# A change to a kernel

A Trainium2 kernel in raw Bass. Each change is traced through the code before it is run; then its result is given, and at the end why.

## The inputs

From the reference program:

~~~python
D_MODEL = 1024
BATCH = 1
SEQ = 128
DEPTH = 2
DEC_BATCH = 1
DEC_SEQ = 512
PAST_LEN = 128
GRID_W = 64
N_MIXERS = 2
N_MLA = (DEPTH + 1) // 2
N_CONV = DEPTH // 2
N_HEADS = 8
Q_LORA = 512
KV_LORA = 256
QK_NOPE = 128
QK_ROPE = 64
QK_DIM = QK_NOPE + QK_ROPE
V_DIM = 128
ROPE_THETA = 10000.0
CONV_WIDTH = 31
CONV_PAD = (CONV_WIDTH - 1) // 2
D_FF = ((8 * D_MODEL // 3 + 255) // 256) * 256
Q_BLOCK = 128
EPS = 1e-6
kernel_name = "hybrid_mla_conformer_diffusion_step"
_drawn_inputs = setup_inputs
def setup_inputs(seed: int = 0) -> dict:
    key = jax.random.key(seed)
    ks = iter(jax.random.split(key, 64))
    f32 = jnp.float32
    def w(shape, fan_in, mult=1.0):
        return jax.random.normal(next(ks), shape, f32) * (mult * fan_in ** -0.5)
    def gain(shape):
        return 1.0 + 0.02 * jax.random.normal(next(ks), shape, f32)
    def bias(shape):
        return 0.01 * jax.random.normal(next(ks), shape, f32)
    D = D_MODEL
    return {
        "x_prompt": jax.random.normal(next(ks), (BATCH, SEQ, D), f32),
        "x_sample": jax.random.normal(next(ks), (DEC_BATCH, DEC_SEQ, D), f32),
        "cache_ckv": jax.random.normal(next(ks), (DEC_BATCH, N_MLA, PAST_LEN, KV_LORA), f32),
        "cache_kpe": jax.random.normal(next(ks), (DEC_BATCH, N_MLA, PAST_LEN, QK_ROPE), f32),
        "c": jax.random.normal(next(ks), (DEC_BATCH, D), f32),
        "c_ctx": jax.random.normal(next(ks), (D,), f32),
        "w_mod": w((DEPTH, D, 6 * D), D, 0.5),
        "b_mod": bias((DEPTH, 6 * D)),
        "norm_mix": gain((DEPTH, D)),
        "norm_ffn": gain((DEPTH, D)),
        "mla_w_dq": w((N_MLA, D, Q_LORA), D),
        "mla_q_norm": gain((N_MLA, Q_LORA)),
        "mla_w_uq": w((N_MLA, Q_LORA, N_HEADS * QK_DIM), Q_LORA),
        "mla_w_dkv": w((N_MLA, D, KV_LORA + QK_ROPE), D),
        "mla_kv_norm": gain((N_MLA, KV_LORA)),
        "mla_w_ukv": w((N_MLA, KV_LORA, N_HEADS * (QK_NOPE + V_DIM)), KV_LORA),
        "mla_q_hnorm": gain((N_MLA, QK_DIM)),
        "mla_k_hnorm": gain((N_MLA, QK_DIM)),
        "mla_w_o": w((N_MLA, N_HEADS * V_DIM, D), N_HEADS * V_DIM),
        "conv_w_pw1": w((N_CONV, D, 2 * D), D),
        "conv_b_pw1": bias((N_CONV, 2 * D)),
        "conv_w_dw": w((N_CONV, CONV_WIDTH, D), CONV_WIDTH),
        "conv_b_dw": bias((N_CONV, D)),
        "conv_ln_g": gain((N_CONV, D)),
        "conv_ln_b": bias((N_CONV, D)),
        "conv_w_pw2": w((N_CONV, D, D), D),
        "conv_b_pw2": bias((N_CONV, D)),
        "ffn_w_gate": w((DEPTH, D, D_FF), D),
        "ffn_w_up": w((DEPTH, D, D_FF), D),
        "ffn_w_down": w((DEPTH, D_FF, D), D_FF),
    }
def setup_inputs(seed=0):
    import zlib
    import numpy as np
    out = dict(_drawn_inputs(seed))
    spreads = {}
    factors = {'cache_ckv': 6.065,
     'cache_kpe': 8.0,
     'b_mod': 4.171,
     'norm_mix': 2.968,
     'norm_ffn': 6.611,
     'mla_q_norm': 8.0,
     'mla_kv_norm': 2.949,
     'mla_q_hnorm': 8.0,
     'mla_k_hnorm': 8.0,
     'conv_b_pw1': 64.0,
     'conv_b_dw': 52.423,
     'conv_ln_g': 64.0,
     'conv_ln_b': 64.0,
     'conv_b_pw2': 64.0}
    for name, (base, spread) in spreads.items():
        noise = np.random.default_rng([zlib.crc32(name.encode()), seed]).standard_normal(out[name].shape)
        drawn = base * np.exp(spread * noise) if base else spread * noise
        out[name] = __import__('jax').numpy.asarray(drawn.astype(out[name].dtype))
    for name, factor in factors.items():
        out[name] = (out[name] * factor).astype(out[name].dtype)
    return out
~~~

## The kernel

This version passes the check below. Parts that the changes do not touch are left out, as marked.

~~~python
from contextlib import ExitStack
import numpy as np
import concourse.bass as bass
from concourse import mybir
P = 128
F32 = mybir.dt.float32
F32R = mybir.dt.float32r
I32 = mybir.dt.int32
ALU = mybir.AluOpType
ACT = mybir.ActivationFunctionType
CTX, LAT = 128, 512
TOK = CTX + LAT
PAST = 128
KEYS = CTX + PAST + LAT
D = 1024
KT = D // P
HALF = TOK // 2
HEADS, NOPE, ROPE, VD = 8, 128, 64, 128
QK = NOPE + ROPE
QL, KVL = 512, 256
QLT, KVT = QL // P, KVL // P
FF = 2816
FT = FF // P
TAPS, PAD = 31, 15
GRID_W = 64
THETA = 10000.0
EPS = 1e-6
RUN = CTX + PAD + LAT
GPW = RUN + 2 * PAD + 3
PE_TAPS = (11, 8, 7, 7, 7, 7, 10, 19)
ACT_TAPS = 3
TAPS_BEHIND = 12
TAP0 = tuple(sum(PE_TAPS[:i]) for i in range(KT))
CHALF = (RUN + 1) // 2
DIAG_SLOTS = 15
QT = TOK // P
NKT = KEYS // P
DOWN_K = ((6, 6, 6, 4), (6, 6, 6, 4))
HW = TOK + 4
SHIFTS = HALF + 2
FIRST_ACTS = (0, 3)
FIRST_SCALED = (0, 4)
HID_SLOTS = 8
HID_ROOM = 10
UNIT = 2048
BLOCK = 512
RING = 2 * UNIT // BLOCK
# ... lines 48 to 54 stand in the diff
V1 = {"b_mod": 0, "norm_mix": 96, "norm_ffn": 112}
V2, NV2 = {}, 0
for _n, _w in (("q_norm", 4), ("kv_norm", 2), ("b_pw1", 16), ("b_dw", 8), ("ln_g", 8), ("ln_b", 8),
               ("b_pw2", 8), ("c", 8), ("c_ctx", 8), ("gq", 1), ("gk", 1), ("gq_pe", 1), ("gk_pe", 1)):
    V2[_n] = NV2
    NV2 += _w
def rope_tables():
    t = np.arange(LAT)
    ax = ROPE // 2
    inv = (1.0 / (THETA ** (np.arange(0, ax, 2, dtype=np.float32) / np.float32(ax)))).astype(np.float32)
    ar = (t // GRID_W).astype(np.float32)[:, None] * inv[None, :]
    ac = (t % GRID_W).astype(np.float32)[:, None] * inv[None, :]
    cos = np.concatenate([np.cos(ar), np.cos(ar), np.cos(ac), np.cos(ac)], axis=1).T
    sin = np.concatenate([np.sin(ar), np.sin(ar), np.sin(ac), np.sin(ac)], axis=1).T
    rot = np.zeros((P, P), np.float32)
    q = ROPE // 4
    for b in range(0, P, ROPE // 2):
        for i in range(q):
            rot[b + q + i, b + i] = -1.0
            rot[b + i, b + q + i] = 1.0
    return (np.concatenate([cos, cos]).astype(np.float32), np.concatenate([sin, sin]).astype(np.float32), rot)
COLG = 32
GROUPS = P // COLG
N_ROWS = 6
ROW_SLOTS = 4
RB_STEP = 0
GLU_RB_STEP = KT - 1
EARLY_DIAGS = 8
FIRST_DIAGS = 6
SHIFT_DIAGS = 12
MIDWAY = 4
FIRST_BG = 5
LOW_BY_DMA = 2
SUM_BY_DMA = 6
SHIFT_TAP = 6
CENTRE_BY_DMA = 2
EARLY = 2
N_HALF = 2 * (12 - FIRST_BG)
MOD_SLOTS = 4
HOLD = 12
PE_HALVES = {(0, 4): 0, (0, 6): 1, (0, 8): 2, (0, 10): 3, (0, 12): 4, (0, 14): 5, (0, 16): 9, (0, 18): 10, (0, 20): 11,
             (1, 4): 12, (1, 6): 13}
PE_ORDER = list(PE_HALVES.values())
PART_AFTER = (8, 14, 20)
PARTS = (6, 7, 8)
PE_BEFORE = (2, 5, 8, 9)
BG_SLOTS = 6
BG_AT = ((), (0, 1), (2,), (3,), (4,), (5,), (6,), (7,))
def bg_half(l, kind, a):
    return PE_HALVES.get((l, a)) if kind == "gate" else None
def bg_turn(l, kind, a):
    return PE_HALVES.get((l, a)) if kind == "up" else None
def bg_part(l, kind, a):
    return PART_AFTER.index(a) if l == 0 and a in PART_AFTER and kind == "up" else None
LAST_DOWN = (1, len(DOWN_K[1]) - 1)
N_VEC = 18
Y_GROUPS = ((0, 4), (4, 7), (7, 8))
def tile_order():
    o = [("x", t) for t in range(QT)] + ["vec"]
    o += [("stat", "mix0"), ("turn", "mix0"), ("rb", "mix0"), ("mrow", 0), ("mods", 0), ("mrow", 1), ("mods", 1)]
# ... lines 115 to 118 left out
    for h in range(HEADS):
        more = h + 1 < HEADS
        rows = h < N_ROWS
# ... lines 122 to 130 left out
        o += [("pt", h, t) for t in range(3, QT)] + [("ma", h, 0)] * (rows and h > 0)
        o += [("o", h, 0)]
        o += [("o", h, 1), ("o", h, 2)]
        if more:
            last = [("rk", h + 1)] + [("ma", h, 1)] * rows
            o += [("v", h + 1)] + (last[::-1] if h % 2 else last)
    o += [("wo", m) for m in range(KT)]
    def ffn(l):
        r = [("stat", f"ffn{l}"), ("gate", l, 0), ("rb", f"ffn{l}"), ("gate", l, 1), ("up", l, 0), ("up", l, 1)]
        for kind, a, _ in ffn_steps(l):
            if kind == "pair":
                r += [("gate", l, a), ("gate", l, a + 1), ("up", l, a), ("up", l, a + 1)] if a else []
            else:
                r += [("down", l, a, 0)]
                for m in range(1, KT):
                    r += ([("y", m - 1)] if (l, a) == LAST_DOWN else []) + [("down", l, a, m)]
# ... lines 147 to 151 left out
    o += [("srow", "ln"), ("stat", "ln"), ("turn", "ln"), "mu", ("rb", "ln")] + [("pw2", m) for m in range(KT)] + ffn(1)
    o += [("y", KT - 1)]
    return {n: i for i, n in enumerate(o)}
def ffn_steps(l):
    steps, f = [], 0
    for c, n in enumerate(DOWN_K[l]):
        end = sum(DOWN_K[l][:c + 1])
# ... lines 159 to 161 left out
        steps.append(("down", c, end - n))
    return steps
def program(nc, x_prompt, x_sample, cache_ckv, cache_kpe, c, c_ctx, w_mod, b_mod, norm_mix, norm_ffn,
# ... lines 165 to 171 left out
    with ctx:
# ... lines 173 to 293 left out
        EYE = small("EYE", [P, P])
# ... lines 295 to 327 left out
        PS = ctx.enter_context(nc.psum_tensor("PS", [P, 8, 512], F32))
# ... lines 329 to 345 left out
        def tile2(name):
            s = T[name] % 4
            return PS[:, 2 * s:2 * s + 2, :]
# ... lines 349 to 389 left out
        def ffn_units(l):
            for kind, a, f0 in ffn_steps(l):
                if kind == "pair":
                    units.append((("gate", l, a), *full(KT, w_gate[l], a * P)))
                    units.append((("up", l, a), *full(KT, w_up[l], a * P)))
                else:
                    n = DOWN_K[l][a]
                    for m in range(0, KT, 2):
                        units.append((("down", l, a, m), *full(n, w_down[l][f0 * P:(f0 + n) * P], m * P)))
        ffn_units(0)
        for i in range(KT):
            g = [(lambda r, j=j: r.rearrange("p (k n) -> p k n", k=KT)[:, :, j * P:(j + 1) * P],
                  cols(w_pw1[0], j * D + i * P, P)) for j in range(2)]
            units.append((("glu", i), UNIT, g))
        for m in range(0, KT, 2):
            units.append((("pw2", m), *full(KT, w_pw2[0], m * P)))
        ffn_units(1)
        U = {u[0]: i for i, u in enumerate(units)}
        landed = []
        count = [0, 0]
        for i, u in enumerate(units):
            count[i % 2] += 16 * len(u[2])
            landed.append(count[i % 2])
        LAST = {"dq": lambda n: ("dq", n[1] + 1), "dkv": lambda n: ("dkv", min(n[1] + 1, KVT)),
                "head": lambda n: ("vt" if n[1] else "qn", n[1]), "wo": lambda n: ("wo", n[1] + 1),
                "gate": lambda n: ("gate", n[1], n[2] + 1), "up": lambda n: ("up", n[1], n[2] + 1),
                "down": lambda n: ("down", n[1], n[2], n[3] + 1), "glu": lambda n: ("b", n[1]),
                "pw2": lambda n: ("pw2", n[1] + 1)}
        unit_last = [LAST[u[0][0]](u[0]) for u in units]
        TWO_PART = ("ck", "ffn0", "ffn1")
        NORMS, DIAGS, nsum, ndiag = {}, {}, 0, 0
        for n, adds in (("ck", KVT), ("cq", QLT), ("ffn0", KT), ("mix1", KT), ("mu", KT - SUM_BY_DMA), ("ffn1", KT)):
            nsum += adds - 1
            NORMS[n] = nsum
        for n in ["mix0", "ck"] + [("rk", h) for h in range(HEADS)] + ["ffn0", "mix1", "ln", "ffn1"]:
            DIAGS[n] = ndiag
            ndiag += 2 if isinstance(n, tuple) or n in TWO_PART else QT
        SQ_BASE, nsq = {}, 0
        for n, tiles in (("mix0", QT), ("ck", KVT), ("cq", QLT), ("ffn0", KT), ("mix1", KT), ("ln", KT - 1), ("ffn1", KT)):
            SQ_BASE[n] = nsq
            nsq += tiles
        FIRST = {"ffn0": 0, "mix1": 1, "ffn1": 2}
        APPLY = {"mix0": 0, "ffn0": 1, "mix1": 2, "ln": 3, "ffn1": 4}
        moved = [U[("glu", LOW_BY_DMA)] <= u < U[("glu", LOW_BY_DMA)] + KT for u in range(len(units))]
        RING_AT = [U[("up", l, FAST_FROM)] for l in range(2)]
        RING_END = [U[("glu", 0)], len(units)]
        def ringed(u):
            return any(a <= u < b for a, b in zip(RING_AT, RING_END))
        def layer(u):
            return 0 if u < RING_END[0] else 1
        def fast(u):
            return ringed(u) and units[u][0][0] in ("gate", "up")
        BLK, FASTN, GATES, UPS, nblk = {}, {}, {}, {}, 0
        for u in range(len(units)):
            if not ringed(u):
                continue
            BLK[u] = nblk
            nblk += FAST if fast(u) else units[u][1] // BLOCK
            if fast(u):
                FASTN[u] = len(FASTN)
# ... lines 450 to 462 stand in the diff
            first = BLK[RING_AT[layer(block_unit[b])]]
            return max((a for a in range(first, b) if slot[a] == slot[b]), default=None)
        def unit_freed(eng, u):
            if RING_END[0] <= u < RING_END[0] + 2:
                block_used(eng, max(b for b in range(BLK[RING_AT[1]]) if slot[b] // (RING // 2) == u % 2))
            elif u >= 2:
                filled(eng, unit_last[u - 2])
        def plain_before(u):
            return sum(not ringed(v) for v in range(u + 1))
        def low_there(eng, u):
            if ringed(u):
                eng.wait_ge(sem("block_low"), BLK[u] + (FAST if fast(u) else units[u][1] // BLOCK))
            elif moved[u]:
                eng.wait_ge(glu_low[u % 2], 16 * sum(moved[u % 2:u + 1:2]))
            else:
                eng.wait_ge(lo_done, plain_before(u) - sum(moved[:u]))
        def ring(w, b):
            return w[:].rearrange("p s (q n) -> p (s q) n", n=BLOCK)[:, slot[b], :]
        def four(ap):
            return ap.rearrange("p (k n) -> p k n", n=P)
        def block_source(b):
            u = block_unit[b]
            i = b - BLK[u]
            if not fast(u):
                return four(RAW[:, u % 2, i * BLOCK:(i + 1) * BLOCK])
            r = RAW[:, u % 2, :].rearrange("p (k n) -> p k n", k=KT)
            return (r[:, 0:HALF_K, 0:P], r[:, HALF_K:KT, 0:P], S2[:], S1[:], S3[:], S4[:], r[:, HALF_K:KT, P:2 * P])[i]
        def place_freed(eng, b):
            a = before(b)
            if a is not None:
                block_used(eng, a)
            else:
                first = RING_AT[layer(block_unit[b])]
                filled(eng, unit_last[first - 2 if slot[b] // (RING // 2) == first % 2 else first - 1])
        def block_used(eng, b):
            u = block_unit[b]
            i = b - BLK[u]
            if not fast(u):
                filled(eng, unit_last[u])
            elif i < FAST - 2:
                eng.wait_ge(sem("fast_used"), (FAST - 2) * FASTN[u] + i + 1)
            else:
                kind, l, a = units[u][0]
                filled(eng, (kind, l, a + i - (FAST - 2)))
        n_late = [0]
        block = ctx.enter_context(nc.Block())
        @block.sync
        def _(sp):
            def late(dst, src):
                sp.dma_start(dst, src).then_inc(sem("late_landed"), 16)
                n_late[0] += 16
            def load_late():
                late(ROT[:], const["rot"])
                late(TAPROWS[:], w_dw[0])
                late(CROWS[:, 0:KVL], cache_ckv[0, 0])
                for j in range(2):
                    late(CROWS[:, KVL + j * ROPE:KVL + (j + 1) * ROPE], cache_kpe[0, 0])
            def load_mods(h, part, c0, n):
                for k in range(KT):
                    w = w_mod[0, k * P:(k + 1) * P, 0:2 * D].rearrange("p (c n) -> p c n", c=2)
                    c = 512 * h + c0
                    sp.dma_start(MODS[h][k][:, :, c0:c0 + n], w[:, :, c:c + n]).then_inc(mods_landed[part][k // 2], 16)
# ... lines 525 to 655 left out
        def _(pe):
# ... lines 657 to 680 left out
            def unscaled(name, w, a, wait, between, used=None):
                ps = begin(name)
                o = [ps[:, 0, 0:HALF], ps[:, 1, 0:SHIFTS]]
                for k in range(KT):
# ... lines 685 to 688 left out
                                 k == 0, k == KT - 1)
                    if k == KT - 1:
                        ins.then_inc(mm_done, 1)
                    elif used is not None:
                        ins.then_inc(used, 1)
                    between(k)
            def product(name, w, a, kt, step, xh, xl, n=HALF, between=None):
                ps = begin(name)
                o = halves(ps, n)
                for k in range(kt):
                    wa = a + k * step
                    ins = split3(o, w[0][:, wa:wa + P], w[1][:, wa:wa + P],
                                 [(xh[:, k, i * n:(i + 1) * n], xl[:, k, i * n:(i + 1) * n]) for i in range(2)],
                                 k == 0, k == kt - 1)
                    if between is not None and k < kt - 1:
                        between(k)
                return ins
            def pair(names, w, xh, xl, wait, between=None, done=0):
                ps = [begin(n) for n in names]
                for k in range(KT):
                    wait(k)
                    for j in range(2):
                        if j == 0 and k < done:
                            continue
                        wa = k * 256 + j * P
                        ins = split3(halves(ps[j]), w[0][:, wa:wa + P], w[1][:, wa:wa + P],
                                     [(xh[:, k, i * HALF:(i + 1) * HALF], xl[:, k, i * HALF:(i + 1) * HALF]) for i in range(2)],
                                     k == (0 if j else done), k == KT - 1)
                        if k == KT - 1:
                            ins.then_inc(mm_done, 1)
                        if between is not None:
                            between(k, j)
            def weight(w, k, j):
                b, c = w[0] + k // 2, k % 2 * 256 + j * P
                return ring(WH, b)[:, c:c + P], ring(WL, b)[:, c:c + P]
            def ring_begin(name):
                u = U[name]
                assert u == n_unit[0], name
                n_unit[0] += 1
                low_there(pe, u)
                return (BLK[u],)
            def quarter_product(out, b, xh, xl, first, after=None):
                pe.wait_ge(sem("block_low"), b + 1)
                wh, wl = ring(WH, b), ring(WL, b)
                for k in range(HALF_K):
                    c = slice(k * P, (k + 1) * P)
                    mm(out, wh[:, c], xh(k), start=first and k == 0, stop=False, skip_group_check=True)
                    mm(out, wh[:, c], xl(k), start=False, stop=False, skip_group_check=True)
                    ins = mm(out, wl[:, c], xh(k), start=False, stop=k == HALF_K - 1, skip_group_check=True)
                return ins
            def fast_pair(kind, l, a):
                u = U[(kind, l, a)]
                assert u == n_unit[0], (kind, l, a)
                n_unit[0] += 1
                b, q = BLK[u], FASTN[u]
# ... lines 744 to 755 stand in the diff
                whole = lambda x: (lambda k: x[:, k, :])
                one = begin(n2)[:, 0, 0:HALF]
                quarter_product(one, b, h(HH, 0, 0), h(HL, 0, 0), True).then_inc(sem("fast_used"), 1)
                between(0)
                two = begin(n1)
                quarter_product(two[:, 0, 0:HALF], b + 1, h(HH, HALF_K, 0), h(HL, HALF_K, 0), True).then_inc(sem("fast_used"), 1)
                between(1)
                copied(1)
                spread_ready(1)
                quarter_product(one, b + 2, whole(T2H), whole(T2L), False).then_inc(sem("fast_used"), 1)
                between(2)
                spread_ready(2)
                quarter_product(two[:, 1, 0:HALF], b + 3, whole(T1H), whole(T1L), True).then_inc(sem("fast_used"), 1)
                between(3)
                copied(2)
                spread_ready(3)
                quarter_product(one, b + 4, h(HH, 0, HALF), h(HL, 0, HALF), False).then_inc(sem("fast_used"), 1)
                between(4)
                copied(3)
                quarter_product(two[:, 1, 0:HALF], b + 5, h(HH, HALF_K, HALF), h(HL, HALF_K, HALF), False).then_inc(mm_done, 1)
                between(5)
                copied(4)
                spread_ready(4)
                quarter_product(one, b + 6, whole(T4H), whole(T4L), False).then_inc(mm_done, 1)
                between(6)
            def half_rows(ps, j, step):
                for g in range(GROUPS):
                    k = GROUPS * step + g
                    i = KT * PE_ORDER.index(j) + k
                    if g == 0:
                        pe.wait_ge(sem("modb_landed"), 16 * (i + GROUPS))
                    ins = mm(ps[COLG * g:COLG * (g + 1), 1, :].rearrange("p (h c) -> p h c", h=2), SC[:, k, :], MODB[i % MOD_SLOTS], start=(step == 0), stop=(step == 1))
                ins.then_inc(sem("modb_used"), 1)
            def turn_half_rows(ps, j):
                pe.wait_ge(sem("half_turned"), PE_ORDER.index(j) + 1)
                for g in range(GROUPS):
                    ins = mm(ps[COLG * g:COLG * (g + 1), 1, 0:8], PICK[:], BGTURN[:, :, g, 0:2], start=True, stop=True)
                ins.then_inc(sem("half_summed"), 1)
            def part_sums(ps, q):
                pe.wait_ge(sem("bg_summed"), q + 1)
                for g in range(GROUPS):
                    ins = mm(ps[COLG * g:COLG * (g + 1), 1, 8:16], PICK[:], BGSUM[:, :, :, g], start=True, stop=True)
                ins.then_inc(sem("part_picked"), 1)
            def hold_clock(ps, steps):
                for _ in range(steps):
                    mm(ps[:, 1, 384:512], EYE[:], ONES[:], start=True, stop=True)
            def quarters(rows, g):
                return rows.rearrange("p (t g c) -> p t g c", g=GROUPS, c=COLG)[:, :, g, :]
            def stat(n, before=0, after=0):
                ps = begin(("stat", n))
                hold_clock(ps, before)
                pe.wait_ge(sem("sq_added"), NORMS[n])
                for g in range(GROUPS):
                    ins = mm(ps[COLG * g:COLG * (g + 1), 0, 0:QT * COLG], ONES[:, 0:COLG], quarters(SUM[:], g), start=True, stop=True)
                ins.then_inc(mm_done, 1)
# ... lines 811 to 842 left out
            def turn_sums():
                out = begin(("turn", "mix0"))
# ... lines 845 to 856 left out
            def first_rows():
                for k in range(0, KT, 2):
                    if k == KT - 2:
                        spread(("rb", "mix0"), diagn, DIAGS["mix0"])
                    if k == 0:
                        rows = begin(("mrow", 0))
                    pe.wait_ge(mods_landed[0][k // 2], 32)
                    for g in range(GROUPS):
                        i = k + g // 2
                        ins = mm(rows[COLG * g:COLG * (g + 1), 0, :], SC[:, i, :], MODS[0][i][:, g % 2, :],
                                 start=(k == 0), stop=(k == KT - 2))
                ins.then_inc(mm_done, 1)
            def later_rows(q):
                rows = begin(("mrow", 1)) if q == 0 else tile2(("mrow", 1))
                for k in range(0, KT, 2):
                    pe.wait_ge(mods_landed[1 + q][k // 2], 32)
                    for g in range(GROUPS):
                        i = k + g // 2
                        ins = mm(rows[COLG * g:COLG * (g + 1), q, 0:256], SC[:, i, :], MODS[1][i][:, g % 2, 256 * q:256 * (q + 1)],
# ... lines 876 to 957 left out
            def head_sums(h):
# ... lines 959 to 963 left out
                rows = [ps[COLG * g:COLG * (g + 1), 0, :] for g in range(GROUPS)]
                nq, nk = QT * COLG, NKT * COLG
                for g in range(GROUPS):
                    mm(rows[g][:, 0:nq], ONES[:, 0:COLG], quarters(QSQ[:], g), start=True, stop=False)
                for g in range(GROUPS):
                    mm(rows[g][:, 0:nq], ONES[lo:hi, 0:COLG], quarters(PESQ[lo:hi, :], g), start=False, stop=True)
                for g in range(GROUPS):
                    ins = mm(rows[g][:, nq:nq + nk], ONES[:, 0:COLG], quarters(KSQ[:], g), start=True, stop=True)
# ... lines 972 to 1006 left out
            def scores(h, t):
# ... lines 1008 to 1014 left out
                for part, last in ((KPH, False), (KPL, True)):
                    for o, k in zip(outs, keys):
                        ins = mm(o, QP[h % 2][:, q], part[:, k], start=False, stop=last)
                ins.then_inc(mm_done, 1)
            def turn(h, t):
# ... lines 1020 to 1079 left out
            for h in range(HEADS):
# ... lines 1081 to 1094 left out
                for t in range(3):
                    turn(h, t)
# ... lines 1097 to 1101 left out
                for t in range(3, QT):
                    turn(h, t)
# ... lines 1104 to 1127 left out
            def ffn(l):
                n = f"ffn{l}"
                w = unit_begin(("gate", l, 0))
                unscaled(("gate", l, 0), w, 0, g_wait(n), lambda k: stat(n) if k == 3 else None)
                unscaled(("gate", l, 1), w, P, g_wait(n), lambda k: spread_parts(("rb", n), DIAGS[n], QT) if k == RB_STEP else None,
                         sem("g_used"))
                for kind, a, f0 in ffn_steps(l):
                    if kind == "pair":
                        for g in ("gate", "up"):
                            if g == "gate" and a == 0:
# ... lines 1138 to 1147 left out
                    else:
                        for m in range(0, KT, 2):
                            w = ring_begin(("down", l, a, m))
                            for j in range(2):
                                ps = begin(("down", l, a, m + j))
# ... lines 1153 to 1155 left out
                                for k in range(DOWN_K[l][a]):
# ... lines 1157 to 1160 left out
                                    ins = split3(halves(ps), wh, wl,
                                                 [(HIDH[:, hs, i * HALF:(i + 1) * HALF], HIDL[:, hs, i * HALF:(i + 1) * HALF])
                                                  for i in range(2)], k == 0, k == DOWN_K[l][a] - 1)
# ... lines 1164 to 1166 left out
            def output_rows(k):
                ps = begin(("y", k))
                was_read(pe, ("down", *LAST_DOWN, k))
# ... lines 1170 to 1172 left out
            def last_output(ps, w, j, f0):
                n = DOWN_K[1][LAST_DOWN[1]]
# ... lines 1175 to 1189 left out
                was_read(pe, ("down", *LAST_DOWN, KT - 1))
# ... lines 1191 to 1238 left out
            means, rows = begin(("srow", "ln")), begin(("stat", "ln"))
            def square_sums(k):
                for g in range(GROUPS):
# ... lines 1242 to 1246 left out
                    ins = mm(rows[COLG * g:COLG * (g + 1), 0, 0:3 * P], ONES[:, 0:COLG], LNQ[m][:, halves3[g % 2]],
# ... lines 1248 to 1262 left out
            ps = begin(("turn", "ln"))
# ... lines 1264 to 1286 left out
        def _(act):
# ... lines 1288 to 1301 left out
            def round_blocks(u, upto):
                while n_block[0] < min(upto, BLK[RING_AT[1]] if layer(u) == 0 else nblk):
                    b = n_block[0]
                    v = block_unit[b]
                    i = b - BLK[v]
# ... lines 1307 to 1323 left out
            def first_copy(n, dst, j, base=None):
# ... lines 1325 to 1327 left out
                if base is None:
# ... lines 1329 to 1332 left out
            def apply(norm, l, half, between=None):
                for k in range(KT):
                    act.wait_ge(sem("t_ready"), KT * APPLY[norm] + k + 1)
                    if norm in FIRST:
                        if k < KT - 1:
                            act.wait_ge(sem("g_used"), (KT - 1) * FIRST[norm] + k + 1)
                        else:
                            filled(act, ("b", 0) if norm == "mix1" else ("gate", l, 1))
# ... lines 1341 to 1344 left out
                    if between is not None:
# ... lines 1346 to 1355 left out
            rows = lambda a: a.rearrange("(r p) -> r p", p=P)
            vector = lambda a: a.rearrange("l n -> (l n)")
            vec(ROWS2[V2["c"]:V2["c"] + KT, :], rows(vector(c)))
            vec(ROWS2[V2["c_ctx"]:V2["c_ctx"] + KT, :], rows(c_ctx))
            vec(ROWS[0:96, :], rows(vector(b_mod)))
            vec(ROWS[96:112, :], rows(vector(norm_mix)))
            vec(ROWS[112:128, :], rows(vector(norm_ffn)))
            for n, a in (("q_norm", q_norm), ("kv_norm", kv_norm), ("b_pw1", b_pw1), ("b_dw", b_dw),
                         ("ln_g", ln_g), ("ln_b", ln_b), ("b_pw2", b_pw2)):
                r = rows(vector(a))
# ... lines 1366 to 1536 left out
            def whole_tiles(l):
# ... lines 1538 to 1544 left out
                for k in range(KT):
# ... lines 1546 to 1550 left out
                    else:
                        filled(act, ("gate", l, 1))
                    A(HH[:, k, 0:TOK], HFULL[k // HALF_K][:, k % HALF_K, :], ACT.Copy).then_inc(sem("part_hi"), 1)
                    if k == 2:
                        first_copy(("gate", l, 1), ACTV[1], 1)
# ... lines 1556 to 1560 left out
            def last_spread_high(l):
                act.wait_ge(sem("tx_made"), 4 * l + 2)
                filled(act, ("gate", l, FAST_FROM + 1))
# ... lines 1564 to 1567 left out
            def first_copied(u):
                kind, l, a = units[u][0]
                if kind == "gate":
# ... lines 1571 to 1574 left out
                copied(u, 0, (ACTV if kind == "gate" else TMP)[0][:, 0:HALF], tile2((kind, l, a + 1))[:, 0, 0:HALF])
            def fast_copies(u):
                kind, l, a = units[u][0]
                q, b = FASTN[u], BLK[u]
                n1, n2 = (kind, l, a), (kind, l, a + 1)
                dst = ACTV if kind == "gate" else TMP
                ps1, ps2 = tile2(n1), tile2(n2)
# ... lines 1582 to 1588 left out
                else:
                    added(6 if kind == "gate" else 8)
                    first_copied(u)
                    round_blocks(u, b + 2 + lead)
                copied(u, 2, dst[0][:, HALF:TOK], ps2[:, 0, 0:HALF])
# ... lines 1594 to 1599 left out
                copied(u, 4, dst[1][:, HALF:TOK], ps2[:, 0, 0:HALF])
                round_blocks(u, b + 5 + lead)
                if kind == "gate":
# ... lines 1603 to 1607 left out
                    filled(act, n2)
                    A(ACTV[1][:, 0:HALF], ps2[:, 0, 0:HALF], ACT.Silu).then_inc(free_of(n2), 1)
                    round_blocks(u, b + 7 + lead)
                else:
# ... lines 1612 to 1614 left out
                    was_read(act, n2)
# ... lines 1616 to 1623 left out
            def ffn(l):
                n = f"ffn{l}"
                round_units(U[("up", l, 0)])
                first_copy(("gate", l, 0), SQ[1], 0)
# ... lines 1628 to 1630 left out
                for kind, a, f0 in ffn_steps(l):
                    if kind == "pair" and a > FAST_FROM:
                        fast_copies(U[("gate", l, a)])
                        fast_copies(U[("up", l, a)])
                    elif kind == "pair":
                        round_units(U[("gate", l, a)] + 1)
# ... lines 1637 to 1641 left out
                        else:
                            round_blocks(U[("up", l, a)], BLK[U[("up", l, a)]] + RING // 2)
                        for j in range(2 if a else 0):
# ... lines 1645 to 1647 left out
                            n = ("gate", l, a + j)
# ... lines 1649 to 1658 left out
                    else:
                        ending = l == 0 and a == len(DOWN_K[0]) - 1
                        for m in range(KT):
                            if m % 2 == 0:
                                u = U[("down", l, a, m)]
                                round_blocks(u, BLK[u] + LEAD)
                            if ending and m == MIDWAY:
                                round_units(U[("glu", 0)])
                            if ending:
                                was_read(act, ("down", l, a, m))
# ... lines 1669 to 1797 left out
        def _(dve):
# ... lines 1799 to 1816 left out
            def weight_sum(u, i):
                a11, a12, a22 = [block_source(BLK[u] + j) for j in (0, 1, 6)]
                a21 = RAW[:, u % 2, :].rearrange("p (k n) -> p k n", k=KT)[:, 0:HALF_K, P:2 * P]
                if FASTN[u]:
                    before = next(v for v in FASTN if FASTN[v] == FASTN[u] - 1)
                    dve.wait_ge(sem("block_low"), BLK[before] + (3, 2, 4, 5)[i] + 1)
# ... lines 1823 to 1829 left out
            def low_blocks(u, upto, sums=True):
                while n_block[0] < min(upto, BLK[RING_AT[1]] if layer(u) == 0 else nblk):
                    b = n_block[0]
                    v = block_unit[b]
                    i = b - BLK[v]
# ... lines 1835 to 1921 left out
            def turn_half(j, ps):
                r = PE_ORDER.index(j)
                dve.wait_ge(sem("modb_used"), 2 * (r + 1))
                if r:
                    dve.wait_ge(sem("half_summed"), r)
                V.transpose(BGTURN[:].rearrange("p i g c -> p (i g c)"), ps[:, 1, :]).then_inc(sem("half_turned"), 1)
            def read_half(j, ps):
                r = PE_ORDER.index(j)
                dve.wait_ge(sem("half_summed"), r + 1)
                l, part = divmod(FIRST_BG + j // 2, 6)
                at = 8 * part + j % 2 * 4
                src = ps[:, 1, 0:8].rearrange("p (k s) -> p k s", s=2)
                b = VT1[:, V1["b_mod"] + 48 * l + at:V1["b_mod"] + 48 * l + at + 4]
                for s in range(2):
                    ins = V.tensor_tensor(MODV[:, l, s, at:at + 4], src[:, :, s], b, ALU.add)
                link(ins)
                if j % 2:
                    mod_gains(l, part)
# ... lines 1940 to 1962 left out
            def part_read(q, ps):
                dve.wait_ge(sem("part_picked"), q + 1)
                l, part = divmod(FIRST_BG + PARTS[q] // 2, 6)
                at = 8 * part + PARTS[q] % 2 * 4
                src = ps[:, 1, 8:16].rearrange("p (s k) -> p k s", s=2)
                b = VT1[:, V1["b_mod"] + 48 * l + at:V1["b_mod"] + 48 * l + at + 4]
                for s in range(2):
                    ins = V.tensor_tensor(MODV[:, l, s, at:at + 4], src[:, :, s], b, ALU.add)
                link(ins)
# ... lines 1972 to 2004 left out
                V.tensor_tensor(HL[:, k, 0:TOK], HFULL[k // HALF_K][:, k % HALF_K, :], HH[:, k, 0:TOK].bitcast(F32),
                                ALU.subtract).then_inc(sem("h_ready"), 1)
            def whole_apply(norm_name, l, half):
                was_read(dve, ("rb", norm_name))
                scale_tile(norm_name, l, half, 0)
                scale_tile(norm_name, l, half, 1)
                for k in range(KT):
                    if k + 2 < KT:
                        scale_tile(norm_name, l, half, k + 2)
                    whole_low(k)
            def spreads(l):
                h11, h12, h21, h22 = [HFULL[i][:, :, t:t + HALF] for i in range(2) for t in (0, HALF)]
                for out, x, y, after in ((h11, h12, h11, 0), (h12, h22, h12, 0), (h22, h22, h11, 1), (h21, h21, h22, 3)):
                    if after:
                        dve.wait_ge(sem("tx_made"), 4 * l + after)
                    V.tensor_tensor(out, x, y, ALU.subtract).then_inc(sem("tx_made"), 1)
            def spread_low(l, n):
                dve.wait_ge(sem("tx_high"), 4 * l + (1, 2, 4, 3)[n - 1])
                low, x, high = ((T2L[:], HFULL[1][:, :, HALF:TOK], T2H[:]), (T1L[:], HFULL[0][:, :, 0:HALF], T1H[:]),
                                (HL[:, 0:HALF_K, HALF:TOK], HFULL[0][:, :, HALF:TOK], HH[:, 0:HALF_K, HALF:TOK]),
                                (T4L[:], HFULL[1][:, :, 0:HALF], T4H[:]))[n - 1]
                V.tensor_tensor(low, x, high.bitcast(F32), ALU.subtract).then_inc(sem("tx_low"), 1)
            def first_lows(u):
                b = BLK[u]
                low_blocks(u, b + 2, False)
                weight_sum(u, 0)
                weight_sum(u, 1)
                spread_low(layer(u), 1)
                low_blocks(u, b + 4, False)
                spread_low(layer(u), 2)
                weight_sum(u, 2)
                spread_low(layer(u), 3)
                low_blocks(u, b + 5, False)
                weight_sum(u, 3)
                low_blocks(u, b + 7, False)
                spread_low(layer(u), 4)
            def hidden_low(l, f, j):
                dve.wait_ge(sem("hid_hi"), FT * l + f + 1)
                V.tensor_tensor(HIDL[:, f % HID_SLOTS, :], TMP[j][:], HIDH[:, f % HID_SLOTS, :].bitcast(F32),
                                ALU.subtract).then_inc(sem("hid_ready"), 1)
            def fast_posts(u):
                kind, l, a = units[u][0]
                q, b = FASTN[u], BLK[u]
                n1, n2 = (kind, l, a), (kind, l, a + 1)
                up = kind == "up"
                rows, turn, part = bg_half(l, kind, a), bg_turn(l, kind, a), bg_part(l, kind, a)
                dst = TMP if up else ACTV
                ps1, ps2 = tile2(n1), tile2(n2)
                left, right = slice(0, HALF), slice(HALF, TOK)
                def gate_there(n, tile):
                    if a > FAST_FROM:
                        dve.wait_ge(sem("fast_act"), 2 * (GATES[u] - 1) + n)
                    else:
                        was_read(dve, ("gate", l, a + tile))
                lead = LEAD - (3 if u in RING_AT else 0)
                low_blocks(u, b + 1 + lead)
# ... lines 2061 to 2073 stand in the diff
                    gate_there(1, 1)
                    V.tensor_tensor(TMP[1][:, right], TMP[1][:, right], ACTV[1][:, right], ALU.mult).then_inc(sem("fast_mult"), 1)
# ... lines 2076 to 2081 stand in the diff
                    V.tensor_tensor(TMP[0][:], TMP[0][:], ACTV[0][:], ALU.mult).then_inc(sem("fast_mult"), 1)
                    filled(dve, n2)
                    was_read(dve, ("gate", l, a + 1))
# ... lines 2085 to 2092 stand in the diff
                scale_tile(norm_name, l, half, 0)
                for k in range(KT):
                    if k + 1 < KT:
                        scale_tile(norm_name, l, half, k + 1)
                    low_tile(l, half, k, k + 1 < KT)
                    if midway is not None and k == MIDWAY:
                        midway()
            def residual(n, m, l, which):
                halved = n == ("down", *LAST_DOWN, KT - 1)
                if halved:
                    dve.wait_ge(sem("down_half"), 1)
                else:
                    filled(dve, n)
                for bank, a, b, t, s in PSEGS:
                    if halved and bank:
                        ins.then_inc(sem("x_half"), 1)
                        filled(dve, n)
                    g = MODV[:, l, s, 8 * which + m:8 * which + m + 1]
                    ins = V.scalar_tensor_tensor(out=X[:, m, t:t + b - a], in0=tile2(n)[:, bank, a:b], scalar=g,
                                                 in1=X[:, m, t:t + b - a], op0=ALU.mult, op1=ALU.add)
                ins.then_inc(free_of(n), 1)
            V.memset(SC[:], 0.0).then_inc(sem("sc_zero"), 1)
            link(V.memset(KPSS[:], 0.0))
            link(V.memset(EPSV, EPS))
            V.memset(ONES[:], 1.0).then_inc(sem("ones_set"), 1)
            dve.wait_ge(sem("eye_landed"), 16)
            V.tensor_reduce(out=PICK[:], in_=EYE[:].rearrange("p (g c) -> p c g", g=GROUPS),
                            op=ALU.add, axis=mybir.AxisListType.X).then_inc(sem("pick_made"), 1)
            V.tensor_reduce(out=PICK2[:], in_=EYE[:].rearrange("p (e c n) -> p c n e", e=2, c=2)[:, :, 0:2, :],
                            op=ALU.add, axis=mybir.AxisListType.X).then_inc(sem("pick_made"), 1)
            for t in range(QT):
                n = ("x", t)
                filled(dve, n)
                V.tensor_copy(X[:, :, t * P:(t + 1) * P], flat(tile2(n)).rearrange("p (k c) -> p k c", c=P)).then_inc(free_of(n), 1)
            filled(dve, "vec")
            ps = tile2("vec")
            V.tensor_copy(VT1[:], ps[:, 0, 0:P])
            V.tensor_copy(VT2[:], ps[:, 0, P:P + NV2]).then_inc(free_of("vec"), 1)
            was_read(dve, "vec")
            link(V.tensor_tensor(GQK[:], VT2[:, V2["gq"]:V2["gq"] + 1], VT2[:, V2["gk"]:V2["gk"] + 1], ALU.mult))
            def split_first(half):
                c = slice(half * UNIT // 2, (half + 1) * UNIT // 2)
                V.tensor_tensor(WL[:, 0, c], RAW[:, 0, c], WH[:, 0, c].bitcast(F32),
                                ALU.subtract).then_inc(lo_done if half else sem("lo_first"), 1)
            n = ("turn", "mix0")
            filled(dve, n)
            sums = flat(tile2(n))[:, 0:TOK].rearrange("p (t g c) -> p t g c", t=QT, g=GROUPS)[:, :, :, 0]
            V.tensor_reduce(out=HST[:, 0:QT], in_=sums, op=ALU.add, axis=mybir.AxisListType.X).then_inc(free_of(n), 1)
            was_read(dve, n)
            link(V.tensor_scalar(RS[:, 0, 0:QT], HST[:, 0:QT], 1.0 / D, EPS, ALU.mult, ALU.add))
            inverse_root()
            def low_first():
                dve.wait_ge(sem("hi_first"), 1)
                split_first(0)
                n_lo[0] += 1
# ... lines 2148 to 2375 left out
            def residuals(name, l, which, norm_name, chunk=None):
                nl, half = {"ffn0": (0, 1), "mix1": (1, 0), "ffn1": (1, 1), None: (0, 0)}[norm_name]
                for m in range(KT):
                    if chunk is not None:
                        if m % 2 == 0:
                            low_blocks(U[name(m)], BLK[U[name(m)]] + LEAD)
# ... lines 2382 to 2386 left out
                    if chunk is not None and l == 0 and not norm_name:
# ... lines 2388 to 2394 left out
                    if m % 2 == 0 and chunk is None:
# ... lines 2396 to 2403 left out
            def ffn(l):
# ... lines 2405 to 2409 left out
                scaled_first(("gate", l, 0), ACTV[0], SQ[1])
                scaled_first(("gate", l, 1), ACTV[1], ACTV[1])
                spreads(l)
                for kind, a, f0 in ffn_steps(l):
                    if kind == "pair" and a > FAST_FROM:
                        fast_posts(U[("gate", l, a)])
# ... lines 2416 to 2419 left out
                    elif kind == "pair":
                        split_units(U[("gate", l, a)] + 1)
# ... lines 2422 to 2430 left out
                    else:
                        residuals(lambda m: ("down", l, a, m), l, 5, "mix1" if l == 0 and a == len(DOWN_K[0]) - 1 else None, a)
# ... lines 2433 to 2530 left out
            for g in range(2):
                rows = EYE[:].rearrange("p (e g c) -> p g c e", e=2, g=2)[:, g, 0:1, :]
                link(V.tensor_reduce(out=LNSS[:, g:g + 1], in_=rows, op=ALU.add, axis=mybir.AxisListType.X))
                V.tensor_scalar(PAIRS[g][:], ONES[:], LNSS[:, g:g + 1], None, ALU.mult).then_inc(sem("pairs_made"), 1)
            n = ("turn", "ln")
# ... lines 2536 to 2595 left out
~~~

## The check

Each version is built for the chip and then run in the instruction-level simulator with its race detector on. The run must end, and the outputs must be finite and agree with the reference within bounds. A version can fail by a data race, a semaphore race, a deadlock, NaN or inf, wrong values, a read of memory that it has not written, or a refusal by the build. The simulator fills memory that was never written with NaN and refuses most reads of bytes that still belong to an earlier tile.

## Change 1, to the kernel above

~~~diff
--- before.py
+++ after.py
@@ -48,7 +48,7 @@
 LEAD = 7
 FAST = 7
 FAST_FROM = 2
-RING_GAP = 3
+RING_GAPS = (("down", 0, 0, 2), ("down", 0, 1, 2), ("down", 0, 2, 2))
 SEGS = ((0, CTX, 0), (CTX, TOK, 1))
 PSEGS = ((0, 0, CTX, 0, 0), (0, CTX, HALF, CTX, 1), (1, 0, HALF, HALF, 1))
 CSEGS = ((0, 0, CTX, 0), (0, CTX + PAD, CHALF, CTX), (1, 0, RUN - CHALF, CHALF - PAD))
@@ -450,13 +450,13 @@
                 GATES[u] = sum(units[v][0][0] == "gate" for v in FASTN if v < u)
                 UPS[u] = sum(units[v][0][0] == "up" for v in FASTN if v < u)
         block_unit = [u for u in BLK for _ in range(FAST if fast(u) else units[u][1] // BLOCK)]
-        last_chunk = BLK[U[("down", 0, len(DOWN_K[0]) - 1, 0)]]
+        gap_at = [BLK[U[n]] for n in RING_GAPS]
         slot, place = [], 0
         for b, u in enumerate(block_unit):
             if b == BLK[RING_AT[layer(u)]]:
                 place = RING_AT[layer(u)] % 2 * RING // 2
-            if b == last_chunk:
-                place += RING_GAP
+            if b in gap_at:
+                place += 1
             slot.append(place % RING)
             place += 1
         def before(b):
@@ -744,12 +744,12 @@
                 rows, turn, part = bg_half(l, kind, a), bg_turn(l, kind, a), bg_part(l, kind, a)
                 n1, n2 = (kind, l, a), (kind, l, a + 1)
                 def between(i):
-                    if turn is not None and i == 3:
+                    if turn is not None and i == 5:
                         turn_half_rows(tile2(n2), turn)
                     if part is not None and i == 3:
                         part_sums(tile2(n2), part)
-                    if rows is not None and i in (0, 5):
-                        half_rows(tile2(n2), rows, i // 5)
+                    if rows is not None and i in (0, 6):
+                        half_rows(tile2(n2), rows, i // 6)
                 copied = lambda n: pe.wait_ge(sem("fast_copied"), 4 * q + n)
                 spread_ready = lambda n: pe.wait_ge(sem("tx_low"), 4 * l + n)
                 h = lambda x, k0, t0: (lambda k: x[:, k0 + k, t0:t0 + HALF])
@@ -2061,13 +2061,11 @@
                 dve.wait_ge(sem("fast_used"), (FAST - 2) * q + 2)
                 dve.wait_ge(sem("fast_copied"), 4 * q + 1)
                 V.tensor_tensor(dst[0][:, left], ps1[:, 0, 0:HALF], dst[0][:, left], ALU.add).then_inc(sem("fast_added"), 1)
+                if turn is not None:
+                    turn_half(turn, tile2(("gate", l, a + 1)))
                 low_blocks(u, b + 4 + lead)
                 dve.wait_ge(sem("fast_copied"), 4 * q + 4)
                 V.tensor_tensor(dst[1][:, right], dst[1][:, right], P5[q % 2][:], ALU.add).then_inc(sem("fast_added"), 1)
-                if turn is not None:
-                    read_half(turn, ps2)
-                if part is not None:
-                    part_read(part, ps2)
                 low_blocks(u, b + 5 + lead)
                 if up:
                     dve.wait_ge(sem("fast_added"), 2 * q + 2)
@@ -2076,6 +2074,10 @@
                 filled(dve, n1)
                 V.tensor_tensor(dst[0][:, right], ps1[:, 1, 0:HALF], dst[0][:, right], ALU.add).then_inc(free_of(n1), 1)
                 low_blocks(u, b + 6 + lead)
+                if part is not None:
+                    part_read(part, ps2)
+                if turn is not None:
+                    read_half(turn, ps2)
                 if up:
                     was_read(dve, n1)
                     gate_there(2, 0)
@@ -2085,8 +2087,6 @@
                     V.tensor_tensor(TMP[1][:, left], ps2[:, 0, 0:HALF], ACTV[1][:, left], ALU.mult).then_inc(free_of(n2), 1)
                     for j in range(2):
                         hidden_low(l, a + j, j)
-                if rows is not None:
-                    turn_half(rows, ps2)
                 low_blocks(u, b + 7 + lead)
             def apply(norm_name, l, half, midway=None):
                 was_read(dve, ("rb", norm_name))
~~~

### Trace

1. The diff, hunk by hunk.
- Hunk 1: `RING_GAP = 3` becomes `RING_GAPS`, three units `("down", 0, c, 2)`, c = 0, 1, 2.
- Hunk 2: `slot[]` gains +1 at each of those units instead of +3 at `("down", 0, 3, 0)`. It touches the `WH`/`WL` ring slots, `before`, `place_freed` and `unit_freed`.
- Hunk 3, PE: `turn_half_rows` moves from i = 3 to i = 5. The second `half_rows` step moves from i = 5 to i = 6. Both write bank 1 of `tile2(n2)`; `modb_used` and `half_summed` move with them.
- Hunk 4, DVE: `turn_half` now runs in the up unit, after the first add, reading `tile2(("gate", l, a + 1))`. `read_half` and `part_read` leave this place.
- Hunk 5: `part_read` and `read_half` follow `low_blocks(u, b + 6 + lead)`.
- Hunk 6: `turn_half(rows, ps2)` leaves the end of the gate unit.

2. Ring numbers. `RING = 2 * 2048 // 512 = 8`. A fast unit takes 7 blocks. A down unit of 6 k-tiles takes 6·256/512 = 3 blocks, one of 4 k-tiles takes 2.
The total shift by the last chunk of layer 0 is 3 in both versions, so the slots of `("down", 0, 3, *)` are unchanged. `unit_freed` for the first two glu units takes the last block per ring half from `slot`, and those last 8 blocks keep their slots. Layer 1 resets `place`.

3. Is a slot overwritten while in use? `place_freed` waits on `before(b)`, the latest earlier block with the same slot, recomputed from the new `slot`. The skipped slot is reused 15 blocks later, an older and already satisfied wait. Reuse stays ordered.

4. Can the gaps deadlock? For the seven blocks from a gap onward, `before(b) = b − 7` instead of b − 8. Let D be the first block of a gapped down chunk; m = 0 holds D..D+2, the gap is at D+3, so D+3..D+9 wait on D−4..D+2.
- `fast_posts(up)`, b = D − 7, ends with `low_blocks(u, b + 7 + lead)` = D+7, so blocks up to D+6, which needs D−1 = b+6 used, i.e. `filled(n2)`. DVE passed `filled(dve, n2)` earlier in the same call.
- Earlier stages: `b + 4 + lead` reaches D+3, needing b+3; beyond `copied(1)`, which DVE has already waited for, PE product b+3 needs `spread_ready(2)` and `block_low`. `b + 5 + lead` reaches D+4, needing b+4, which needs `copied(2)`. On ACT `copied(u, 2, ...)` comes before the `round_blocks` that go that far. `b + 6 + lead` reaches D+5, needing `filled(n1)`, just waited for.
- Down m = 0: `round_blocks(u, D + 7)` is already met. Down m = 2: up to D+9, needing D+2, `filled(("down", l, c, 1))`, whose PE work needs only blocks D..D+2.
The ACT lines 1594 to 1599 are left out. On the printed lines no cycle forms.

5. PSUM tiles. `tile2` takes `s = T[name] % 4`. The order per pair is gate a, gate a+1, up a, up a+1: four consecutive names, four different slots s, s+1, s+2, s+3. The gate `n2` tile is slot s+1; its next owner is four names later.

6. The new read in `turn_half`: `V.transpose(BGTURN, ps[:, 1, :])` of the gate `n2` tile, after `modb_used >= 2(r+1)`. That count is raised by `half_rows` step 1, now at `between(6)` of the gate unit, after the last product. Step 0 used `start=True` per column group, step 1 accumulates; products in between go to bank 0 of that tile and to `n1`. The write is complete before the read.

7. Bank conflict with ACT on that tile? ACT's `Silu` reads `ps2[:, 0, 0:HALF]`, bank 0; the transpose reads bank 1. Different banks.

8. Who keeps slot s+1 from being refilled while the transpose reads it? `free_of(gate n2)` is raised by ACT's `Silu` alone, in both versions, so `begin` does not cover the transpose. The order must come through other semaphores. New chain: the transpose raises `half_turned`; PE waits for it in `turn_half_rows` at `between(5)` of the up unit (l, a); every later PE instruction follows that wait.
- (0, 4): the next owner of slot s+1 is gate 7, begun in `fast_pair("gate", 0, 6)`, after up 4 ends on PE.
- At a chunk end the next owner is instead `("down", l, c, 1)`, and that name also follows the up unit on PE.
- (1, 6): next owner `("down", 1, 0, 1)`, after up 6.
The wait on `half_turned` closes this in every case.

9. Can `half_turned` block? DVE reaches `turn_half` after `fast_used >= 5q+2`, `fast_copied >= 4q+1` and `low_blocks` up to `b + 1 + lead` plus unprinted lines; these depend on PE products b, b+1 or little later. For r > 0 it waits `half_summed >= r`, raised in an earlier up unit. PE waits for it only after product b+5. Does product b+5 need DVE work placed after `turn_half`? Such work is merely delayed, as `turn_half` needs nothing from products past b+1. Blocks b..b+6 were lowered by the previous unit's final `low_blocks`. No cycle.

10. `BGTURN`: the overwrite for r waits `half_summed >= r`, the completion of the previous PE reader. The reader waits `half_turned >= r+1`. Both directions are ordered, and the counts follow `PE_ORDER` 0..10 once each.

11. Bank 1 of the up `n2` tile. `part_sums` writes columns 8:16 at i = 3, `turn_half_rows` columns 0:8 at i = 5, each `start=True, stop=True`. The Trainium skill, "PSUM — Partial Sum Buffer", states that a first matmul clears bits and not data, so columns 8:16 survive.

12. Does `part_read` collide with `turn_half_rows` in that bank? Units a = 8, 14, 20 have both. `part_read` waits only `part_picked >= q+1` (i = 3), and now precedes `read_half`, which holds the wait on `half_summed`. Before it DVE has passed `filled(dve, n1)`, raised by product b+5, and `low_blocks(u, b + 6 + lead)`. `turn_half_rows` is issued right after product b+5, so `filled(n1)` does not cover it.
- `low_blocks` reaches block b+12, whose predecessor is b+4, or b+5 under a gap. a = 8: if chunks end after pairs 4, 10, 16, 20, the next unit is gate 10, no gap; the wait is on b+4. Covering would need `filled(n2)` from b+6.
- a = 14 is the same; a = 20 is followed by chunk 3, now without a gap.
Nothing printed orders the DVE read of `ps[:, 1, 8:16]` against the PE write of `ps[:, 1, 0:8]`, all four quadrants. The same skill page states that two engines on one bank and quadrant collide even at disjoint columns. In the old code both writes sat at i = 3 and `read_half` came first; there `half_summed` preceded `part_sums`, and `part_picked` closed the pair the other way round, with `read_half` at risk only until line order on DVE — `read_half` waited `half_summed` alone while `part_sums` followed on PE; no unseen line is claimed for that case.

13. Release: both reads precede the DVE multiply that raises `free_of(n2)`, as before. `MODV` writes move later within one call, ahead of their consumers.

14. Weighing. Ring, deadlock and reuse checks close. The one open item is step 12: `part_read` at (0, 8) against `turn_half_rows`, disjoint bytes in one bank, unordered by printed lines. The passing code held a mirror pair, `read_half` of columns 0:8 against `part_sums` into 8:16 right after `half_summed`, equally unordered in print, which is evidence that the check does not flag disjoint columns, though not proof; the timing overlap is closer now. Byte-level accesses are all ordered: `half_turned` closes the riskiest new one, the late transpose. A pass is forecast, with a bank conflict the main alternative.

Verdict before the run: it passes the check (chance of passing: 62 in 100).

### Result

The version failed with a data race.

~~~text
PsumBankConflict: PSUM bank conflict (core 0): DVE READ(PS) and the earlier PE WRITE(PS) both use PSUM bank 7, partitions 0-31, and nothing orders them: the earlier instruction is PE instruction #3646 and engine DVE is only synchronized with PE instructions through #3645.
Prior Instruction I-5311 :  PE Matmult wait:S[half_turned]>=3 out=[dt.float32@PS_set+3584:[[4096, 32], [1, 8]]] in=[dt.float32@BGTURN_216_set:[[512, 128], [128, 4], [1, 2]], dt.float32@PICK_199_set:[[32, 128], [1, 32]]] start_tensor_calc=True stop_tensor_calc=True tile_size=(128, 32) tile_position=(0, 0) 
Current Instruction I-17476 : DVE TensorTensor wait:S[part_picked]>=1 out=[dt.float32@MODV_201_set+112:[[192, 128], [1, 4]]] in=[dt.float32@PS_set+3592:[[4096, 128], [1, 4]], dt.float32@VT1_195_set+64:[[128, 128], [1, 4]]] op=AluOpType.add 
~~~

## Trying a fix

Step 12 found it. PE #3646, `half_turned` >= 3, is the (0, 8) `turn_half_rows` write at PS+3584; DVE's `part_read` at PS+3592 waits only `part_picked` >= 1, so it knows #3645. `read_half` must come first: its `half_summed` wait covers both writes, at every such unit.

~~~diff
--- before.py
+++ after.py
@@ -2075,8 +2075,8 @@
                 V.tensor_tensor(dst[0][:, right], ps1[:, 1, 0:HALF], dst[0][:, right], ALU.add).then_inc(free_of(n1), 1)
                 low_blocks(u, b + 6 + lead)
+                if turn is not None:
+                    read_half(turn, ps2)
                 if part is not None:
                     part_read(part, ps2)
-                if turn is not None:
-                    read_half(turn, ps2)
                 if up:
                     was_read(dve, n1)
~~~

PE issues `part_sums` at i = 3 and `turn_half_rows` at i = 5, so `half_summed` comes after both writes, and pairs 8, 14 and 20 all have a turn. DVE already made both waits at this place and `turn_half` runs earlier in the call, so the swap adds no cycle and restores the old order of `MODV` writes. The remaining risk is a fault this one hid: the ring gaps in left-out ACT lines, or the late transpose in layer 1. Chance of passing: 86 in 100.

The patched version passed the check.

The run confirms the swap: the race is gone and no second fault showed, though no chip ran the patched version. It cures the fault; `part_read` now also waits behind `half_summed`, and the order inside hunk 5 is given up.

The reason in "so it knows #3645" is false: DVE is ordered through #3645, but not by `part_picked`, because products `b + 4` and `b + 5` follow it on PE; `filled(dve, n1)` reaches #3645. "must come first" is too strong: `part_sums` after `turn_half_rows` would serve too.

## Why change 1 failed

The Trainium skill, "PSUM — Partial Sum Buffer", gives the rule: two engines may not use one bank and quadrant unordered, even at disjoint columns.

Before the change `fast_copied >= 4 * q + 4` covered both writes at `i == 3`, likely through ACT's copy after product `b + 4`; the body of `copied` is not printed. On a chip an overlap depends on timing and, by that page, raises `PSUM_COLLISION`, and the colliding read mostly returns wrong data.

The trace in hindsight. Step 12 named the exact pair, unit and rule: "Nothing printed orders the DVE read of `ps[:, 1, 8:16]`". Step 14 discarded it: "The passing code held a mirror pair … equally unordered in print, which is evidence that the check does not flag disjoint columns".

That mirror pair was assumed unordered without a look at the waits above the old `read_half`. The context line `dve.wait_ge(sem("fast_copied"), 4 * q + 4)` stands just before it. PE's `copied(4)` sits between products `b + 5` and `b + 6`, and `copied(u, 4, ...)` reads `ps2[:, 0, 0:HALF]`, likely after product `b + 4`, hence after `between(3)`. The precedent was therefore likely ordered, and step 12's finding should have decided for a failure by a data race. The close of step 12, which put the old `read_half` "at risk", overlooked the same wait.

Step 12 also assumed chunk ends ("after pairs 4, 10, 16, 20"), though that loop of `ffn_steps` is not printed; they come after pairs 6, 12, 18 and 20, and the finding did not depend on them.

To carry over. When a matmul into a shared PSUM bank is moved later, check that every other engine's access to that bank in the same quadrants, at any columns, is ordered either before it or after it, directly or through other waits. Before counting a similar pair in passing code as precedent, trace the earlier waits that may order it through a third engine.
